# A change to a kernel

A Trainium2 kernel in raw Bass. Each change is traced through the code before it is run; then its result is given, and at the end why.

## The inputs

From the reference program:

~~~python
D_MODEL = 1024
BATCH = 1
SEQ = 256
DEPTH = 2
CTX_LEN = 256
GRID_W = 64
EPS = 1e-6
BR_WIDTH = D_MODEL // 2
N_BRANCH = 3
DA_SUB = 64
DA_VDIM = 2 * DA_SUB
DA_HEADS = BR_WIDTH // DA_VDIM
DA_QK = DA_HEADS * 2 * DA_SUB
BLOCK_Q = 128
ROPE_BASE = 10000.0
ROPE_NF = DA_SUB // 4
HY_WIDTH = BR_WIDTH
HY_SHORT = 3
HY_BANDS = 16
HY_EMB = 1 + 2 * HY_BANDS
HY_HIDDEN = 64
HY_TARGET = 1e-2
HY_FAST_DECAY = 0.3
HY_SLOW_DECAY = 1.5
HY_MIN_DECAY = math.log(HY_TARGET) / HY_SLOW_DECAY
HY_MAX_DECAY = math.log(HY_TARGET) / HY_FAST_DECAY
GM_WIDTH = BR_WIDTH
GM_GROUPS = 8
GM_CHUNK = 128
COL_K = 0
COL_V = COL_K + DA_QK
COL_Q = COL_V + BR_WIDTH
COL_GA = COL_Q + DA_QK
COL_HY = COL_GA + BR_WIDTH
COL_GB = COL_HY + 3 * HY_WIDTH
COL_GM = COL_GB + BR_WIDTH
COL_GC = COL_GM + 2 * GM_WIDTH
COL_MG = COL_GC + BR_WIDTH
COL_END = COL_MG + N_BRANCH * D_MODEL
DEPTH_2 = 1
HEAD_DIM = 64
ROPE_DIM = HEAD_DIM // 4
ROPE_THETA = 500000.0
NORM_EPS = 1e-6
ATTN_SCALE = HEAD_DIM ** -0.5
def setup_inputs(seed=0):
    out = dict(first_inputs(seed))
    for name, value in second_inputs(seed + 1).items():
        if name != "x":
            out[name + "_2"] = value
    return out
def setup_inputs(seed=0):
    import zlib
    import numpy as np
    out = dict(_drawn_inputs(seed))
    spreads = {}
    factors = {'ada_b': 2.77,
     'da_lambda': 6.628,
     'da_subln': 5.5,
     'hy_short_b': 3.892,
     'gm_ln_g': 8.0,
     'gm_ln_b': 8.0,
     'gm_bs': 3.044,
     'nsa_q_gain_2': 6.534,
     'nsa_kc_gain_2': 8.0,
     'nsa_ks_gain_2': 8.0,
     'nsa_kw_gain_2': 8.0,
     'nsa_pe_k_2': 8.0,
     'nsa_pe_v_2': 3.997,
     'moba_q_gain_2': 6.482,
     'moba_k_gain_2': 7.4,
     'g_ple_2': 3.849}
    for name, (base, spread) in spreads.items():
        noise = np.random.default_rng([zlib.crc32(name.encode()), seed]).standard_normal(out[name].shape)
        drawn = base * np.exp(spread * noise) if base else spread * noise
        out[name] = __import__('jax').numpy.asarray(drawn.astype(out[name].dtype))
    for name, factor in factors.items():
        out[name] = (out[name] * factor).astype(out[name].dtype)
    return out
~~~

## The kernel

This version passes the check below. Parts that the changes do not touch are left out, as marked.

~~~python
import math
import numpy as np
import concourse.bass as bass
from concourse import mybir
F32 = mybir.dt.float32
F32R = mybir.dt.float32r
I32 = mybir.dt.int32
ACT = mybir.ActivationFunctionType
ALU = mybir.AluOpType
AXX = mybir.AxisListType.X
P = 128
D = 1024
KT = D // P
TOK = 256
ALL = 2 * TOK
BR = 512
BT = BR // P
# ... lines 18 to 21 left out
SPLIT = 4
# ... lines 23 to 25 left out
FILL = [1] * 7 + [2], [1] * 8
# ... lines 27 to 41 left out
NCMP = 15
# ... lines 43 to 59 left out
def pi_parts():
    parts, rest = [], TWO_PI
    for _ in range(3):
        scale = 2.0 ** (8 - math.ceil(math.log2(rest)))
        part = math.floor(rest * scale) / scale
# ... lines 65 to 74 left out
        self.t, self.kind, self.l, self.j, self.n, self.use = t, kind, l, j, n, use
def plan():
    tiles, extra, uses = [], {}, 0
# ... lines 78 to 192 left out
class Kernel:
# ... lines 194 to 198 left out
    def __init__(self, nc, ins, out):
        self.nc, self.ins, self.out = nc, ins, out
        self.tiles, self.extra = plan()
        self.first = {}
        for T in self.tiles:
            self.first.setdefault((T.kind, T.l), T.t)
        self.sems, self.count, self.table, self.dry = {}, {}, {}, True
        self.memory()
        M, G = self.M, self.G
        self.pair_banks = ((M[0], M[1], M[2]), (M[3], G[2], G[3]))
# ... lines 209 to 215 stand in the diff
            assert key not in self.table, key
            self.table[key] = (sem, self.count[sem])
            return None, 1
        assert self.table[key] == (sem, self.count[sem]), key
        return self.sems[sem], 1
    def at(self, *key):
        if self.dry:
            return None, 0
        sem, value = self.table[key]
        return self.sems[sem], value
# ... lines 226 to 255 left out
    def memory(self):
        nc, sb = self.nc, self.sb
        self.G = [nc.alloc_psum_tensor(f"gemm_bank{i}", [P, 512], F32) for i in range(4)]
        self.M = [nc.alloc_psum_tensor(f"misc_bank{i}", [P, 512], F32) for i in range(4)]
        self.raw = sb("raw", [P, RAW, 1024])
        self.whi = sb("whi", [P, SPLIT, 1024], F32R)
        self.wlo = sb("wlo", [P, SPLIT, 1024], F32R)
        self.x = sb("x", [P, KT, ALL])
        at = nc.sbuf_base
        self.halves = sb("halves", [P, KT, 2 * ALL], F32R)
        self.halves_f = nc.alloc_sbuf_tensor_at("halves_f", [P, KT, 2 * ALL], F32, offset=at)
        self.hhi, self.hlo = self.halves[:, :, 0:ALL], self.halves[:, :, ALL:2 * ALL]
        at = nc.sbuf_base
        self.arena = sb("arena", [P, 24, ALL])
        self.arena_r = nc.alloc_sbuf_tensor_at("arena_r", [P, 24, ALL], F32R, offset=at)
        at = nc.sbuf_base
        self.y = sb("y", [P, 12, ALL])
        self.y_r = nc.alloc_sbuf_tensor_at("y_r", [P, 12, ALL], F32R, offset=at)
        self.tmp = sb("tmp", [P, 5, ALL])
        self.shared = sb("shared", [P, 2048])
        self.stat = sb("stat", [P, 40])
# ... lines 277 to 283 left out
        self.lam_e = [sb(f"lam_e{l}", [P, 4]) for l in range(DEPTH)]
# ... lines 285 to 324 left out
        self.cos, self.sin = self.x[:, 6, TOK:ALL], self.x[:, 7, TOK:ALL]
# ... lines 326 to 358 left out
    def three(self, out, w_hi, w_lo, r_hi, r_lo, first, last):
        mm = self.pe.matmul
        mm(out, w_lo, r_hi, start=first, stop=False)
        mm(out, w_hi, r_lo, start=False, stop=False)
        return mm(out, w_hi, r_hi, start=False, stop=last)
    def pe_feature_joined(self, T, bank, hi, lo, begun=None):
# ... lines 365 to 372 left out
    def pe_bank(self, use):
        if use >= 4:
            self.pe.wait_ge(*self.at("evac", use - 4))
        return self.G[use % 4]
# ... lines 377 to 379 left out
            self.pe.wait_ge(*self.at("tile_lo", T.t))
# ... lines 381 to 385 left out
            m.then_inc(*self.mark("tile_used", "used", T.t))
# ... lines 387 to 389 left out
            self.pe.wait_ge(*self.at("tile_lo", T.t))
# ... lines 391 to 395 left out
            m.then_inc(*self.mark("tile_used", "used", T.t))
            self.pe_next += 1
    def pe_feature(self, T, bank, hi, lo, begun=None, col=0):
# ... lines 399 to 412 left out
    def pe_tiles(self, n):
        for _ in range(n):
            self.pe_tile(self.tiles[self.pe_next])
            self.pe_next += 1
    def pe_tile(self, T):
# ... lines 418 to 424 left out
            pe.wait_ge(*self.at("tile_lo", T.t))
# ... lines 426 to 442 left out
        elif kind in ("k", "q", "hy", "gu", "gate", "esel", "zc", "head", "wout", "wout2", "pgate"):
# ... lines 444 to 447 left out
        elif kind in ("v", "gv", "vm", "vsg"):
            ntt, width = T.n // P, 280 if kind == "vsg" else 512
            order = [(i, kk) for i in range(ntt) for kk in range(2)] if j == 3 else [(i, kk) for kk in range(2) for i in range(ntt)]
            for i, kk in order:
# ... lines 452 to 454 left out
                if T.l:
                    tk = slice(i % 2 * P, (i % 2 + 1) * P)
                    h_hi, h_lo = self.hi(k, i // 2)[:, tk], self.lo(k, i // 2)[:, tk]
                else:
                    tk = slice(i * P, (i + 1) * P)
# ... lines 460 to 474 left out
        elif kind == "cmp":
            which, g = j
# ... lines 477 to 516 left out
        m.then_inc(*self.mark("tile_used", "used", T.t))
# ... lines 518 to 523 left out
        elif (l, g) in self.BESIDE:
# ... lines 525 to 543 left out
    def pe_sum(self, stage, k, n, first=None, last=None):
# ... lines 545 to 548 left out
        first, last = k == 0 if first is None else first, k == KT - 1 if last is None else last
        self.pe.wait_ge(*self.at("sq", stage, k))
        self.pe.matmul(self.sum_bank.get(stage, self.M[0])[:, 0:n], self.c["mean_all"], self.tmp[:, k % 2, 0:n], start=first, stop=last).then_inc(*self.mark("pe_sum", "summed", stage, k))
    def pe_pooled(self, stage, n):
        bank = self.sum_bank.get(stage, self.M[0])[:, 0:n]
# ... lines 554 to 581 left out
        for part in range(2):
# ... lines 583 to 606 left out
        for part in range(2):
# ... lines 608 to 624 left out
    def pe_quad(self):
        pe, n = self.pe, 0
        tiles = self.tiles[FRONT:FRONT + 4]
        for step, (i, k) in enumerate(QUAD):
            T = tiles[i]
            s, c = T.t % SPLIT, slice(k * P, (k + 1) * P)
            if k == 0:
                pe.wait_ge(*self.at("tile_lo", T.t))
                self.pe_bank(T.use)
# ... lines 634 to 636 left out
            m = self.three(self.G[T.use % 4][:, 0:T.n], self.whi[:, s, c], self.wlo[:, s, c], self.hhi[:, k, 0:T.n], self.hlo[:, k, 0:T.n], k == 0, k == KT - 1)
            if k == KT - 1:
                m.then_inc(*self.mark("tile_used", "used", T.t))
            if step in QUAD_ADA:
                self.pe_tiles(2)
            elif step == QUAD_HIDDEN:
                self.pe_hidden(0, 1)
            elif step in QUAD_TURN:
                self.pe_turn(*ASIDE[QUAD_TURN.index(step)])
        assert self.pe_next == FRONT
        self.pe_next += 4
    def rows(self, l, g):
        return self.front_rows if (l, g) in self.FRONT_GROUPS else self.late_rows
    def half(self, s):
        return slice(s * TOK, (s + 1) * TOK)
# ... lines 652 to 658 stand in the diff
            if k == 0:
                self.pe.wait_ge(*self.at("tile_lo", T.t))
                self.pe_bank(T.use)
            if k == n:
                self.pe.wait_ge(*self.at("h", 1, 0, k))
                n += 1
# ... lines 665 to 670 stand in the diff
        if side == 0:
            self.pe.wait_ge(*self.at("tile_lo", T.t))
            self.pe_bank(T.use)
# ... lines 674 to 677 left out
        if side:
            m.then_inc(*self.mark("tile_used", "used", T.t))
    def pe_cross_step(self, T, k, side):
        w, s = slice(k * P, (k + 1) * P), T.t % SPLIT
        return self.three(self.G[T.use % 4][:, self.half(side)], self.whi[:, s, w], self.wlo[:, s, w], self.hi(k, side), self.lo(k, side), k == 0, k == KT - 1)
    def pe_cross(self):
# ... lines 684 to 692 stand in the diff
        self.pe_next += 12
    def pe_first(self):
        self.pe_quad()
# ... lines 696 to 702 left out
    def units(self, l):
        parts = [(0, 0, ALL)] if l else [(0, 0, ALL), (TOK, TOK, TOK)]
        return [(part, h, i) for part in parts for h in range(HEADS) for i in range(2)]
    def pe_scores(self, l, u):
        (q_off, k_off, nkeys), h, i = self.units(l)[u]
        pe, q = self.pe, slice(q_off + i * P, q_off + (i + 1) * P)
        if u:
            pe.wait_ge(*self.at("exp", l, u - 1, 1))
        for m in range(2):
            r = slice(m * 64, (m + 1) * 64)
            mm = pe.matmul(self.M[m][:, 0:nkeys], self.Q[r, h, q], self.K[r, h, k_off:k_off + nkeys], start=True, stop=True)
        mm.then_inc(*self.mark("pe_att", "scores", l, u))
    def pe_attention(self, l):
        pe, units = self.pe, self.units(l)
# ... lines 717 to 722 left out
        for u in range(n):
# ... lines 724 to 735 left out
            pe.wait_ge(*self.at("weights", l, u))
# ... lines 737 to 740 left out
            m.then_inc(*self.mark("pe_att", "w_turned", l, u))
# ... lines 742 to 762 left out
        pe.wait_ge(*self.at("exp", l, n - 1, 1))
# ... lines 764 to 780 left out
    def pe_conv(self, l):
        pe, seqs = self.pe, 1 if l else 2
        hy, ut, freq = self.arena[:, 0:12, :], self.arena[:, 12:16, :], self.freq
# ... lines 784 to 787 left out
        for s in range(seqs):
            for t in range(2):
                b = self.M[(2 * s + t) % 4]
                for c in range(BT):
# ... lines 792 to 794 left out
        pe.wait_ge(*self.at("ut", l, 2 * seqs - 1))
        for s in range(seqs):
            if s:
                pe.wait_ge(*self.at("conv_y", l, s - 1, BT - 1))
# ... lines 799 to 805 stand in the diff
                for par in range(2):
                    pe.matmul(b[:, par * P:(par + 1) * P], freq[:, par, ch], self.idft[:, 2 * par, :], start=True, stop=False)
# ... lines 808 to 814 stand in the diff
        for t in range(ntt):
            self.pe_tiles(LN_FILL[l][t])
            if l == 0 and t == 2:
                self.pe_turn(1, 2)
            pe.wait_ge(*self.at("ln", l, t))
            if t == 0:
                pe.wait_ge(*self.landed(f"gm_ws{l}"))
                pe.wait_ge(*self.at("conv_y", l, 0 if l else 1, BT - 1))
            for j in range(BT):
                for g in range(2):
                    half = slice(g * 64, g * 64 + 64)
                    m = pe.matmul(self.M[t][half, j * P:(j + 1) * P], vt[:, t, j * P + g * 64:j * P + g * 64 + 64], self.gm_ws[:, 2 * j + g, :], start=True, stop=True, tile_position=(0, g * 64))
            m.then_inc(*self.mark("pe_gmlp", "mix", l, t))
    def pe_block1(self, l):
# ... lines 829 to 831 left out
        self.pe_tiles(1)
        self.pe_tiles(len(ROPE))
        if l == 0:
# ... lines 835 to 841 stand in the diff
            self.pe_turn(1, 3)
        self.pe_tiles(6 + (24 if l else 36))
        for o in range(KT):
# ... lines 845 to 907 left out
        tiles = ((j, 6), (j, 7), (8 + j, 12 + j))
# ... lines 909 to 933 left out
        pe, mm, bank, n = self.pe, self.pe.matmul, self.pair_banks[p % 2][0], i + 1
# ... lines 935 to 1041 left out
        self.pe_next = 0
# ... lines 1043 to 1054 left out
    def act_hi(self):
        t, act = self.act_next, self.act
        if t < len(self.tiles) and self.tiles[t].kind != "ada":
            act.wait_ge(*self.raw_landed(t))
            if t >= FRONT + SPLIT:
                held = t - SPLIT
                while held > FRONT + SPLIT and self.tiles[held].kind == "ada":
                    held -= SPLIT
                act.wait_ge(*self.at("used", held))
            act.activation(self.whi[:, t % SPLIT, :], self.raw_tile(t), ACT.Copy).then_inc(*self.mark("tile_hi", "tile_hi", t))
        self.act_next += 1
    def act_tiles(self, n, split=True):
        for _ in range(n):
            if split:
                self.act_hi()
            self.act_tile(self.tiles[self.act_done])
            self.act_done += 1
    def act_tile(self, T):
# ... lines 1073 to 1090 left out
        elif kind in ("k", "q", "zc"):
# ... lines 1092 to 1094 left out
        elif kind in ("v", "gv", "vm", "vsg"):
# ... lines 1096 to 1115 left out
        elif kind == "gate":
# ... lines 1117 to 1122 left out
            act.activation(self.arena_r[:, slot, 0:n], th, ACT.Copy, scale=0.5).then_inc(*self.mark("act_gate", "gate_hi", l, j))
        elif kind == "esel":
            act.wait_ge(*self.at("used", T.t))
            act.activation(self.kept(j), b[:, 0:n], ACT.Tanh, scale=0.5).then_inc(*self.mark("act_evac", "evac", T.use))
        elif kind == "sel":
            act.wait_ge(*self.at("used", T.t))
            act.wait_ge(*self.at("evac", T.use - 2))
            e = T.use % 4
            act.activation(self.tmp[:, e % 2, 0:n], self.M[e][:, 0:n], ACT.Tanh, scale=0.5).then_inc(*self.mark("act_sel", "sel_tanh", T.use))
# ... lines 1132 to 1135 left out
        elif kind == "wout":
            act.wait_ge(*self.at("used", T.t))
# ... lines 1138 to 1143 left out
        elif kind == "head":
            act.wait_ge(*self.at("used", T.t))
            if j >= 2:
                act.wait_ge(*self.at("head_ms", j - 2))
            act.activation(self.Z[:, self.SLOTS[j], :], b[:, 0:TOK], ACT.Identity, bias=self.c["zero"], scale=self.c["head_gain"][:, j:j + 1]).then_inc(*self.mark("act_head", "head_z", j))
            act.activation(self.tmp[:, 0, (j % 2) * TOK:(j % 2 + 1) * TOK], b[:, 0:TOK], ACT.Square).then_inc(*self.mark("act_evac", "evac", T.use))
            self.also("head_zsq", j)
        elif kind == "cmp" and j[1] == 3:
            act.wait_ge(*self.at("used", T.t))
            act.activation(self.cmp_rows, b[0:2 * NCMP, 0:256], ACT.Tanh, scale=0.5)
            act.activation(self.cmp_lin, b[0:2 * NCMP, 0:256], ACT.Copy).then_inc(*self.mark("act_evac", "evac", T.use))
        elif kind == "bgate":
            act.wait_ge(*self.at("used", T.t))
            act.activation(self.bsel[j], self.G[j % 2][:, 0:TOK], ACT.Tanh, scale=0.5).then_inc(*self.mark("act_evac", "evac", T.use))
        elif kind == "up" and j[1] == 1:
            for o in range(2):
                k = 2 * j[0] + o
                act.wait_ge(*self.at("up_sum", k))
                act.activation(self.hi(k, 0), self.acc2[:, k, :], ACT.Copy, scale=0.5).then_inc(*self.mark("act_half", "up_hi", k))
        elif kind == "wout2":
# ... lines 1164 to 1167 left out
            act.activation(self.hi(j, 1), self.x[:, j, 0:TOK], ACT.Copy, scale=self.c["g_ffn"][:, j:j + 1]).then_inc(*self.mark("act_half", "hn_hi", "g_ffn", j))
        elif kind == "ffg":
# ... lines 1170 to 1173 left out
            act.wait_ge(*self.at("used", T.t))
            act.activation(self.tmp[:, 3 + T.use % 2, 0:TOK], self.M[T.use % 4][:, TOK:ALL], ACT.Copy).then_inc(*self.mark("act_ffn", "ffg_low", j))
            act.wait_ge(*self.at("ffn_g", j))
            act.activation(self.tmp[:, T.use % 2, TOK:ALL], self.tmp[:, T.use % 2, 0:TOK], ACT.Tanh, scale=0.5).then_inc(*self.mark("act_ffn", "ffn_tanh", j))
        elif kind == "ffu":
            th = self.tmp[:, T.use % 2, TOK:ALL]
            act.wait_ge(*self.at("used", T.t))
            act.activation(self.tmp[:, 3 + T.use % 2, TOK:ALL], b[:, TOK:ALL], ACT.Copy).then_inc(*self.mark("act_ffn", "ffu_low", j))
            act.wait_ge(*self.at("ffn_mul", j))
            act.activation(self.ah[:, j, :], th, ACT.Copy, scale=0.5).then_inc(*self.mark("act_ffn", "ffn_hi", j))
        elif kind == "pgate":
            act.wait_ge(*self.at("evac", T.use))
            act.activation(self.y[:, j, 0:TOK], self.y[:, j, 0:TOK], ACT.Tanh, scale=0.5).then_inc(*self.mark("act_ple", "ple_tanh", j))
    def act_beside(self, l, g):
        T = next(T for T in self.tiles if T.kind == "ada" and T.l == l and T.j == (g, 3))
        self.act.wait_ge(*self.at("used", T.t))
# ... lines 1190 to 1193 left out
    def act_down_low(self, i):
        if i >= 2:
            self.act.wait_ge(*self.at("down_r", self.DORDER[i - 2]))
        self.act.activation(self.tmp[:, 3 + i % 2, TOK:ALL], self.out_banks[self.DORDER[i]][:, TOK:ALL], ACT.Copy).then_inc(*self.mark("act_down", "down_low", i))
    def act_merged(self, l, k, n):
        self.act.activation(self.mh[:, k, 0:n], self.y[:, k, 0:n], ACT.Copy, scale=0.5).then_inc(*self.mark("act_half", "merged_hi", l, k))
    def kept(self, k):
        return self.arena[:, k if k < KT else k + 8, TOK:ALL]
    def act_hidden(self, l, s):
        self.act.wait_ge(*self.at("hid_arg", l, s))
        self.act.activation(self.hid(l), self.tmp[0:64, 3, TOK:ALL], ACT.Sin).then_inc(*self.mark("act_filter", "hid", l, s))
    def act_tap_sq(self, l):
        act, (taps, sq, _) = self.act, self.tap_rows(l)
        act.wait_ge(*self.at("taps", l))
        for n in range(4):
            act.activation(sq[:, n, :], taps[:, n, :], ACT.Square).then_inc(*self.mark("act_filter", "tap_sq", l, n))
    def act_tap_root(self, l):
        self.act.wait_ge(*self.at("tap_norm", l))
        self.act.activation(self.hy_rs[:], self.M[l][:, 0:BT], ACT.Sqrt, bias=self.c["zero"]).then_inc(*self.mark("act_filter", "tap_root", l))
    def act_kern(self, l, part):
        self.act.wait_ge(*self.at("spec_mm", l, 2 * part + 1))
        self.act.activation(self.odd[:, part, :], self.spec_bank(l, 2 * part + 1)[:, :], ACT.Copy).then_inc(*self.mark("act_filter", "kern_odd", l, part))
# ... lines 1216 to 1230 left out
        self.act_tiles(8, split=False)
# ... lines 1232 to 1234 left out
        self.act_tiles(1, split=False)
# ... lines 1236 to 1240 left out
        for part in range(2):
# ... lines 1242 to 1244 left out
    def act_exps(self, l, u):
        nkeys, c = self.units(l)[u][0][2], 10 * (u % 2)
        self.act.wait_ge(*self.at("maxima", l, u))
        for m in range(2):
            self.act.activation(self.tmp[:, m, 0:nkeys], self.M[m][:, 0:nkeys], ACT.Exp, bias=self.stat[:, c + 2 + m:c + 3 + m], scale=0.125, accum_out=self.stat[:, c + 4 + m:c + 5 + m]).then_inc(*self.mark("act_exp", "exp", l, u, m))
    def act_attention(self, l):
        act, units = self.act, self.units(l)
# ... lines 1252 to 1254 left out
        for u in range(n):
# ... lines 1256 to 1261 left out
            act.wait_ge(*self.at("w_turned", l, u))
# ... lines 1263 to 1265 left out
            if l:
                self.act_tiles(FILL[1][u])
            elif u % 2:
                self.act_tiles(1, split=False)
# ... lines 1270 to 1279 left out
        act.activation(self.tmp[:, 2, 0:P], self.M[0][:, 0:P], ACT.Sqrt, bias=self.c["eps"]).then_inc(*self.mark("act_att", "head_root", l))
    def act_conv(self, l):
        act, seqs = self.act, 1 if l else 2
        self.act_tiles(2)
        for i in range(2 * seqs):
# ... lines 1285 to 1301 stand in the diff
        act, ntt = self.act, 2 if l else 4
        moments, roots = self.ln_moments(ntt)
        if l == 0:
            self.act_hi()
        act.wait_ge(*self.at("ln_var", l, ntt - 1))
        act.activation(roots, moments[:, :, 1], ACT.Sqrt, bias=self.c["eps"]).then_inc(*self.mark("act_gmlp", "ln_root", l))
        for t in range(ntt - 1):
            self.act_tiles(LN_FILL[l][t])
        if l == 0:
            self.act_tiles(1, split=False)
        self.act_tiles(LN_FILL[l][-1] - (l == 0))
    def act_h(self):
        for k in range(KT):
            if k == KT // 2:
                self.act_tiles(8, split=False)
# ... lines 1317 to 1320 left out
            self.act.activation(self.hhi[:, k, :], t, ACT.Copy).then_inc(*self.mark("act_half", "h_hi", 0, k))
# ... lines 1322 to 1324 left out
        for l in range(DEPTH):
            self.act.wait_ge(*self.at("lam_sum", l))
            self.act.activation(self.lam_e[l][:, 0:2], self.lam_e[l][:, 0:2], ACT.Exp).then_inc(*self.mark("act_mod", "lam_exp", l))
# ... lines 1328 to 1346 left out
    def act_cross_root(self, stage, s):
        self.act.activation(self.tmp[:, 2, self.half(s)], self.M[0][:, self.half(s)], ACT.Sqrt, bias=self.c["eps"]).then_inc(*self.mark("act_root", "root", stage, s))
    def act_cross_h(self, s):
        for k in range(KT):
            self.act.wait_ge(*self.at("h_sum", 1, s, k))
            self.act.activation(self.hi(k, s), self.tmp[:, (0, 1, 3, 4)[k % 4], self.half(s)], ACT.Identity, bias=self.mods[1][:, k, s:s + 1]).then_inc(*self.mark("act_half", "h_hi", 1, s, k))
            if s == 0 and k == 3:
                self.act_beside(*CROSS_ADA)
    def act_cross(self):
# ... lines 1356 to 1374 left out
        self.act_tiles(4, split=False)
# ... lines 1376 to 1378 left out
    def act_block1(self, l):
        act, n = self.act, TOK if l else ALL
        if l:
            self.act_tiles(1, split=False)
# ... lines 1383 to 1386 left out
            self.act_first()
            self.act_tiles(4)
        if l == 0:
# ... lines 1390 to 1409 stand in the diff
            if l == 0 and o == 6:
                self.act_tap_sq(1)
        if l == 0:
# ... lines 1413 to 1418 left out
    def act_pair(self, which, z):
        act = self.act
        for g in range(2):
# ... lines 1422 to 1427 stand in the diff
        use = self.extra["turn", which]
        self.act.wait_ge(*self.at("cmp_turned", which))
        hid, to = self.G[use % 4][:, 0:4 * NCMP].rearrange("p (o n) -> p o n", o=2), self.cmp_hid[:]
        if which == "v":
            hid, to = hid.unsqueeze(2).broadcast_to([P, 2, 4, 2 * NCMP]), self.cmp_every
        self.act.activation(to, hid, ACT.Copy, scale=0.5).then_inc(*self.mark("act_evac", "evac", use))
        self.also("hid2", which)
# ... lines 1435 to 1441 left out
    def act_pair_exps(self, p):
        i, j = divmod(p, 4)
        act, st = self.act, self.pair_stat[p % 2]
        for ab in range(2):
            act.wait_ge(*self.at("maxima2", p, ab))
            for kind in range(3):
                c = 3 * ab + kind
                m = act.activation(self.E[:, ab, kind, 0:P * (i + 1)], self.score(p, ab, kind), ACT.Exp, bias=st[:, c:c + 1], scale=self.factor[:, i, j, ab, kind:kind + 1], accum_out=st[:, 6 + c:7 + c])
# ... lines 1450 to 1454 left out
    def act_block2(self):
        act, b, kc, kc_r = self.act, self.M[1], self.kc_t[:, 0, 0:NCMP], self.kc_t[:, 1, 0:NCMP]
        self.act_root(("res", 1), TOK)
        self.act_hn("g_mix")
        act.activation(self.mask[:, 0:P], self.ident, ACT.Copy, scale=0.0)
        act.activation(self.mask[:, P:2 * P], self.c["causal"], ACT.Copy).then_inc(*self.mark("act_half", "mask"))
# ... lines 1461 to 1470 stand in the diff
        act.activation(kc, b[:, 0:NCMP], ACT.Copy)
        act.activation(kc_r, b[:, 0:NCMP], ACT.Square).then_inc(*self.mark("act_cmp", "kc_sq"))
        self.act_tiles(4 + 2)
# ... lines 1474 to 1478 left out
        act.activation(self.hr, self.M[0][0:32, 0:TOK], ACT.Sqrt, bias=self.c["eps"][0:32, :])
        act.activation(kc_r, b[:, 0:NCMP], ACT.Sqrt, bias=self.c["eps"]).then_inc(*self.mark("act_head", "hr_root"))
# ... lines 1481 to 1503 left out
        act.wait_ge(*self.at("used", self.act_done - 1))
        for i in range(2):
            self.act_down_low(i)
        for i, o in enumerate(self.DORDER):
# ... lines 1508 to 1510 left out
            act.activation(self.hi(o, 0), self.x[:, o, 0:TOK], ACT.Copy, scale=self.c["g_ple"][:, o:o + 1]).then_inc(*self.mark("act_half", "hn_hi", "g_ple", o))
# ... lines 1512 to 1516 left out
    def scalar_program(self):
# ... lines 1518 to 1523 left out
        act.activation(self.cond_w[:], self.cond, ACT.Tanh, scale=0.5).then_inc(*self.mark("act_mod", "cond_tanh"))
# ... lines 1525 to 1529 left out
    def own(self, ins):
        self.dve_steps += 1
        ins.then_inc(*self.mark("dve_own", "own", self.dve_steps))
        self.dve.wait_ge(*self.at("own", self.dve_steps))
    def dve_rstd(self, stage, n):
        self.dve.wait_ge(*self.at("root", stage))
        self.dve.reciprocal(self.tmp[:, 2, 0:n], self.tmp[:, 2, 0:n]).then_inc(*self.mark("dve_rstd", "rstd", stage))
        self.dve.wait_ge(*self.at("rstd", stage))
    def dve_lo(self):
        t, dve = self.dve_next, self.dve
        if t < len(self.tiles) and self.tiles[t].kind != "ada":
            dve.wait_ge(*self.at("tile_hi", t))
            dve.tensor_tensor(self.wlo[:, t % SPLIT, :], self.raw_tile(t), self.whi[:, t % SPLIT, :].bitcast(F32), ALU.subtract).then_inc(*self.mark("tile_lo", "tile_lo", t))
        self.dve_next += 1
    def dve_tiles(self, n, split=True):
        for _ in range(n):
            if split:
                self.dve_lo()
            self.dve_tile(self.tiles[self.dve_done])
            self.dve_done += 1
    def dve_tile(self, T):
# ... lines 1551 to 1578 left out
        elif kind == "term" and l and 4 * j[0] + j[1] < KEPT_SEL:
            dve.wait_ge(*self.at("used", T.t))
# ... lines 1581 to 1594 left out
        elif kind == "up":
            pair, br = j
            dve.wait_ge(*self.at("used", T.t))
            for o in range(2):
                k = 2 * pair + o
                dst = self.tmp[:, o, 0:TOK] if br else self.acc2[:, k, :]
                dve.scalar_tensor_tensor(dst, self.bsel[br * 8 + k], 1.0, self.G[(T.use + o) % 4][:, 0:TOK], ALU.add, ALU.mult).then_inc(*self.mark("dve_evac", "evac", T.use + o))
# ... lines 1602 to 1608 left out
        elif kind == "wout2":
            dve.wait_ge(*self.at("used", T.t))
# ... lines 1611 to 1631 left out
        elif kind == "pgate":
            if j == 0:
                self.dve_rstd("g_ple", TOK)
            dve.wait_ge(*self.at("used", T.t))
# ... lines 1636 to 1656 left out
        bank = self.turn_bank(l, g) if aside else self.G[self.extra["ada", l, g] % 4]
# ... lines 1658 to 1698 left out
    def dve_tap_rs(self, l):
        self.dve.wait_ge(*self.at("tap_root", l))
        self.dve.reciprocal(self.hy_rs[:], self.hy_rs[:]).then_inc(*self.mark("dve_filter", "hy_rs", l))
# ... lines 1702 to 1708 left out
        for part, k in enumerate((self.kre, self.kim)):
# ... lines 1710 to 1726 left out
    def dve_normed(self, a, b):
        for k in range(a, b):
            self.dve.tensor_tensor(self.arena[:, 12 + k, :], self.x[:, k, :], self.tmp[:, 2, :], ALU.mult).then_inc(*self.mark("dve_x", "normed", k))
# ... lines 1730 to 1740 left out
        self.dve_tiles(FRONT, split=False)
# ... lines 1742 to 1744 left out
    def dve_lambdas(self):
        v = self.dve
        for l in range(DEPTH):
# ... lines 1748 to 1750 left out
            v.tensor_scalar(e[:, 3:4], e[:, 2:3], -(0.8 - 0.6 * math.exp(-0.3 * l)), None, ALU.add).then_inc(*self.mark("dve_mod", "lam", l))
    def dve_first(self):
        self.dve_tiles(2, split=False)
# ... lines 1754 to 1761 left out
    def dve_trig(self, i, part):
        v, arg, k = self.dve, self.tmp[:, 3, 0:TOK], self.tmp[:, 4, 0:TOK]
        if part == 0:
            v.wait_ge(*(self.at("trig", 0) if i else self.landed("pos")))
            self.own(v.tensor_copy(k, self.pos[:]))
            self.own(v.tensor_scalar(arg, k, self.c["inv_freq"], None, ALU.mult))
            self.dve_turns(arg, k, 4096.0)
        else:
            self.dve_sine(arg, k, shift=0.0 if i else math.pi / 2).then_inc(*self.mark("dve_filter", "trig_arg", i))
# ... lines 1771 to 1779 left out
    def dve_maxima(self, l, u):
        v, nkeys, c, st = self.dve, self.units(l)[u][0][2], 10 * (u % 2), self.stat
        v.wait_ge(*self.at("scores", l, u))
# ... lines 1783 to 1788 stand in the diff
        v.wait_ge(*self.at("lam", l))
# ... lines 1790 to 1809 stand in the diff
            elif u:
                self.dve_tiles(2, split=False)
                self.dve_tiles(1)
# ... lines 1813 to 1816 left out
        if l == 0:
            self.dve_tiles(2, split=False)
# ... lines 1819 to 1825 left out
        v.reciprocal(r, r).then_inc(*self.mark("dve_att", "head_r", l))
        self.dve_tiles(1)
        for h in range(HEADS):
            yh = self.y[:, h, 0:nt]
            v.wait_ge(*self.at("head_spread", l, h))
            v.scalar_tensor_tensor(yh, yh, self.subg[l][:], self.M[1 + h % 2][:, 0:nt], ALU.mult, ALU.mult).then_inc(*self.mark("dve_att", "head_out", l, h))
    def dve_conv(self, l):
        v, seqs = self.dve, 1 if l else 2
        n = seqs * TOK
        hy, freq, t = self.arena[:, 0:12, :], self.freq, self.tmp[:, 0:2, :]
        yre, yim = hy[:, 8:10, :], hy[:, 10:12, :]
        v.wait_ge(*self.at("evac", self.tiles[self.first["hy", l] + 11].use))
# ... lines 1838 to 1843 stand in the diff
                v.wait_ge(*self.at("inv", l, s - 1, BT - 1))
            for part in range(2):
                even, odd = self.M[2 * part][:, :], self.odd[:, part, :]
# ... lines 1847 to 1853 left out
                m.then_inc(*self.mark("dve_conv", "split", l, s, part))
# ... lines 1855 to 1857 left out
            v.wait_ge(*self.at("split", l, s, 0))
            v.tensor_tensor(yre, re, self.kre, ALU.mult)
            v.wait_ge(*self.at("split", l, s, 1))
# ... lines 1861 to 1873 left out
            for c in range(BT):
                yb = self.y[:, 4 + c, o]
                v.wait_ge(*self.at("inv", l, s, c))
                v.wait_ge(*self.at("biased", l, c))
# ... lines 1878 to 1887 left out
    def dve_gmlp(self, l):
        v, st, ntt, early = self.dve, self.stat, 2 if l else 4, 1 if l else 2
# ... lines 1890 to 1917 left out
    def dve_lambda(self, l):
# ... lines 1919 to 1923 left out
        v.tensor_scalar(self.subg[l][:], self.c[f"subln{l}"], 0.2 + 0.6 * math.exp(-0.3 * l), None, ALU.mult).then_inc(*self.mark("dve_mod", "lam_sum", l))
# ... lines 1925 to 1931 left out
    def dve_mod_half(self, part):
# ... lines 1933 to 1935 left out
        bias = self.c["ada_b0"][:, 0:16].rearrange("p (a k) -> p a k", a=2)[:, :, half].unsqueeze(3).broadcast_to([P, 2, 4, 2])
# ... lines 1937 to 1958 left out
    def dve_h_lo(self, k):
        v = self.dve
        v.wait_ge(*self.at("h_hi", 0, k))
        v.tensor_tensor(self.hlo[:, k, :], self.tmp[:, (0, 1, 3, 4)[k % 4], :], self.hhi[:, k, :].bitcast(F32), ALU.subtract).then_inc(*self.mark("dve_half", "h", 0, k))
# ... lines 1963 to 2000 left out
    def dve_cross_rstd(self, stage, s):
        r = self.tmp[:, 2, self.half(s)]
        self.dve.wait_ge(*self.at("root", stage, s))
        self.dve.reciprocal(r, r).then_inc(*self.mark("dve_rstd", "rstd", stage, s))
# ... lines 2005 to 2037 left out
    def dve_block1(self, l):
        v, n = self.dve, TOK if l else ALL
        if l:
            self.dve_tiles(10, split=False)
# ... lines 2042 to 2051 left out
                self.dve_turned(*CROSS_ADA)
                self.dve_mod_gate(1)
            self.dve_tiles(1)
        if l == 0:
# ... lines 2056 to 2076 stand in the diff
                self.dve_taps(1)
                self.dve_tap_sd(1)
                self.dve_mod(1)
# ... lines 2080 to 2088 left out
    def dve_compress(self, which):
        v, pe_t = self.dve, self.c[f"pe_{which}"]
        v.wait_ge(*self.at("cmp_pair", which))
        for g in range(2):
            for half in range(2):
                jj = slice(8 * half, 8 * half + 8)
                blocks = self.cmp_pair[:, g, 8 * half:8 * half + 8 * NCMP].rearrange("p (n b) -> p b n", b=8)
                m = v.tensor_tensor(self.cmp_X[:, jj, g * NCMP:(g + 1) * NCMP], blocks, pe_t[:, jj].unsqueeze(2).broadcast_to([P, 8, NCMP]), ALU.add)
        m.then_inc(*self.mark("dve_cmp", "cmp_x", which))
        v.wait_ge(*self.at("cmp_hi", which))
        v.scalar_tensor_tensor(self.cmp_xl[:], self.cmp_X, 1.0, self.cmp_xh[:].bitcast(F32), ALU.mult, ALU.subtract).then_inc(*self.mark("dve_cmp", "cmp_lo", which))
# ... lines 2100 to 2110 left out
    def dve_cmp_scores(self):
        v, E, top = self.dve, self.Ec, self.cmp_stat[:, 0, :]
        by_row = E.rearrange("p (i h) n -> p i h n", i=2)
        scale = self.factor[:, :, :, :, 3].rearrange("p i j a -> p i (j a)").unsqueeze(3).broadcast_to([P, 2, 8, NCMP])
        v.wait_ge(*self.at("cmp_scores"))
        v.tensor_tensor(by_row, self.M[1][:, 0:16 * NCMP].rearrange("p (i h n) -> p i h n", i=2, h=8), scale, ALU.mult).then_inc(*self.mark("dve_cmp", "cmp_read"))
# ... lines 2117 to 2124 left out
    def dve_pair_maxima(self, p):
        i, j = divmod(p, 4)
        v, st = self.dve, self.pair_stat[p % 2]
        causal = self.mask[:, P - P * i:2 * P]
        v.wait_ge(*self.at("scores2", p))
        for ab, order in enumerate((((0, 2), (1, 2), (0, 0), (0, 1)), ((1, 0), (1, 1))) if i else [[(ab, kind) for kind in range(3)] for ab in range(2)]):
# ... lines 2131 to 2135 left out
            v.scalar_tensor_tensor(b, b, -1.0, self.factor[:, i, j, ab, 0:3], ALU.mult, ALU.mult).then_inc(*self.mark("dve_att", "maxima2", p, ab))
    def dve_pair_weights(self, p):
        i, j = divmod(p, 4)
        v, st, nk = self.dve, self.pair_stat[p % 2], P * (i + 1)
# ... lines 2140 to 2144 left out
        for ab in range(2):
            e = self.E[:, ab, :, 0:nk]
            v.tensor_tensor(e, e, w[:, 3 * ab:3 * ab + 3].unsqueeze(2).broadcast_to([P, 3, nk]), ALU.mult).then_inc(*self.mark("dve_att", "w2", p, ab))
    def dve_pair_values(self, p):
# ... lines 2149 to 2151 left out
        v.tensor_copy(self.Y[:, :, j, i * P:(i + 1) * P], self.pair_banks[p % 2][0][:, 0:2 * P].rearrange("p (r q) -> p r q", r=2)).then_inc(*self.mark("dve_att", "y_pair", p))
# ... lines 2153 to 2166 left out
        v.wait_ge(*self.at("gates2"))
    def dve_block2(self):
        v, kc, kc_r, b = self.dve, self.kc_t[:, 0, 0:NCMP], self.kc_t[:, 1, 0:NCMP], self.M[1]
# ... lines 2170 to 2178 stand in the diff
        own = self.c["cmp_own"].rearrange("p (a h) -> p a h", a=2)
        for r in range(2):
            m = v.tensor_tensor(self.vc_blocks[:, r, :, :], every, own[:, r, :].unsqueeze(2).broadcast_to([8 * NCMP, 4, 64]), ALU.mult)
# ... lines 2182 to 2185 left out
        v.reciprocal(self.hr, self.hr).then_inc(*self.mark("dve_head", "hr"))
        self.own(v.reciprocal(kc_r, kc_r))
# ... lines 2188 to 2196 left out
        v.tensor_tensor(kc, kc, self.cos[:, 31::16], ALU.mult)
        self.own(v.tensor_tensor(rot, rot, self.sin[:, 31::16], ALU.mult))
# ... lines 2199 to 2224 left out
        v.reciprocal(total, total)
# ... lines 2226 to 2242 left out
        self.dve_tiles(2 * FT)
        self.dve_ffn_lo(FT - 1)
        v.wait_ge(*self.at("ple_hi"))
# ... lines 2246 to 2253 stand in the diff
                    v.wait_ge(*self.at("dacc", self.DORDER[i - 2]))
                t = self.tmp[:, 3 + i % 2, 0:TOK]
                v.wait_ge(*self.at("down_low", i))
# ... lines 2257 to 2259 left out
            if i >= 2:
                self.dve_half("g_ple", self.DORDER[i - 2], 0)
        self.dve_half("g_ple", self.DORDER[-1], 0)
# ... lines 2263 to 2287 left out
    def gpsimd_program(self):
        pool, ins = self.pool, self.ins
        for l in range(DEPTH):
# ... lines 2291 to 2297 left out
            pool.wait_ge(*self.at("conv_y", l, 0 if l else 1, BT - 1))
# ... lines 2299 to 2315 left out
    def sync_program(self):
# ... lines 2317 to 2320 left out
        for t in [*range(first), *range(FRONT, second), *range(first, FRONT), *range(second, len(self.tiles))]:
            if first <= t < FRONT:
                sp.wait_ge(*self.at("used", t - LANDINGS))
            elif t >= second:
                sp.wait_ge(*self.at("used" if self.tiles[t - RAW].kind == "ada" else "tile_lo", t - RAW))
# ... lines 2326 to 2360 left out
    tiles = []
# ... lines 2362 to 2433 left out
    tiles.append(np.stack(ups, axis=1).reshape(8, P, 1024))
# ... lines 2435 to 2437 left out
    tiles.append(np.stack([g, u], axis=1).reshape(2 * FT, P, D))
# ... lines 2439 to 2505 left out
        packed, at = np.zeros((P, sum(c for _, _, c in parts)), f), 0
# ... lines 2507 to 2522 left out
~~~

## The check

Each version is built for the chip and then run in the instruction-level simulator with its race detector on. The run must end, and the outputs must be finite and agree with the reference within bounds. A version can fail by a data race, a semaphore race, a deadlock, NaN or inf, wrong values, a read of memory that it has not written, or a refusal by the build. The simulator fills memory that was never written with NaN and refuses most reads of bytes that still belong to an earlier tile.

## Change 1, to the kernel above

~~~diff
--- before.py
+++ after.py
@@ -209,7 +209,7 @@
         up, gate = self.tiles[self.first["ffu", 2]].use, self.tiles[self.first["pgate", 2]].use
         self.sum_bank = {"g_ffn": self.M[(up + 2) % 4], "g_ple": self.G[(gate + 3) % 4]}
         last = (gate + 3) % 4
-        self.DORDER = [last, 4, 5, 6, 7] + [o for o in range(4) if o != last]
+        self.DORDER = [4, last, 5, 6, 7] + [o for o in range(4) if o != last]
     def mark(self, sem, *key):
         self.count[sem] = self.count.get(sem, 0) + 1
         if self.dry:
@@ -652,7 +652,7 @@
     def pe_cross_sum(self, s, k):
         self.pe.wait_ge(*self.at("sq", ("res", 0, s), k))
         self.pe.matmul(self.M[0][:, self.half(s)], self.c["mean_all"], self.tmp[:, k % 2, self.half(s)], start=(k == 0), stop=(k == KT - 1)).then_inc(*self.mark("pe_sum", "summed", ("res", 0, s), k))
-    def pe_cross_queries(self, tiles):
+    def pe_cross_queries(self, tiles, last_ada):
         n = 0
         for step, (i, k) in enumerate(QUAD):
             T = tiles[i]
@@ -665,6 +665,8 @@
             m = self.pe_cross_step(T, k, 0)
             if k == KT - 1:
                 m.then_inc(*self.mark("tile_used", "used", T.t))
+            if step == 5:
+                self.pe_tile(last_ada)
             if step in CROSS_SUMS:
                 self.pe_cross_sum(1, CROSS_SUMS.index(step))
     def pe_cross_keys(self, T, side, lead):
@@ -684,9 +686,9 @@
         queries, moving, keys = (self.tiles[self.pe_next + 4 * i:self.pe_next + 4 * i + 4] for i in range(3))
         for k in range(KT):
             self.pe_cross_sum(0, k)
-        for T in moving:
+        for T in moving[:3]:
             self.pe_tile(T)
-        self.pe_cross_queries(queries)
+        self.pe_cross_queries(queries, moving[3])
         for i, side in CROSS_KEYS:
             self.pe_cross_keys(keys[i], side, (i, side) == (0, 1))
         self.pe_turn(*CROSS_ADA)
@@ -799,7 +801,9 @@
             for part in range(2):
                 for par in (1, 0):
                     pe.matmul(self.M[2 * part + par][:, :], self.dft[:, par, part * P:(part + 1) * P], ut[:, 2 * s + par, :], start=True, stop=True).then_inc(*self.mark("pe_conv", "fwd", l, s, part, par))
-            self.pe_tiles(4 if l else 2)
+            self.pe_tiles(5 if l else 2)
+            if s + 1 < seqs:
+                self.pe_rows(self.tiles[self.pe_next], 0, 4)
             pe.wait_ge(*self.at("spec", l, s))
             for c in range(BT):
                 b, ch = self.M[c], slice(c * P, (c + 1) * P)
@@ -808,7 +812,17 @@
                     m = pe.matmul(b[:, par * P:(par + 1) * P], freq[:, 2 + par, ch], self.idft[:, 2 * par + 1, :], start=False, stop=True)
                 m.then_inc(*self.mark("pe_conv", "inv", l, s, c))
             if s + 1 < seqs:
-                self.pe_tiles(1)
+                self.pe_rows(self.tiles[self.pe_next], 4, 8)
+    def pe_rows(self, T, a, b):
+        s = T.t % SPLIT
+        if a == 0:
+            self.pe.wait_ge(*self.at("tile_lo", T.t))
+        for kk, i in [(kk, i) for kk in range(2) for i in range(4)][a:b]:
+            k, c, tk = 2 * T.j + kk, slice(kk * 512, kk * 512 + 512), slice(i * P, (i + 1) * P)
+            m = self.three(self.G[(T.use + i) % 4][:, :], self.hhi[:, k, tk], self.hlo[:, k, tk], self.whi[:, s, c], self.wlo[:, s, c], k == 0, k == KT - 1)
+        if b == 8:
+            m.then_inc(*self.mark("tile_used", "used", T.t))
+            self.pe_next += 1
     def pe_gmlp(self, l):
         pe, ntt = self.pe, 2 if l else 4
         vt = self.arena[:, 20:24, :]
@@ -835,7 +849,7 @@
             self.pe_tiles(1)
         self.pe_attention(l)
         self.pe_conv(l)
-        self.pe_tiles(4 if l else 1)
+        self.pe_tiles(3 if l else 1)
         self.pe_gmlp(l)
         self.pe_tiles(2)
         if l == 0:
@@ -1285,17 +1299,19 @@
             act.wait_ge(*self.at("u_turned", l, i))
             act.activation(self.arena[:, 12 + i, :], self.M[i][:, :], ACT.Copy).then_inc(*self.mark("act_conv", "ut", l, i))
         self.act_tiles(1)
-        for c in range(BT):
-            act.activation(self.y[:, 4 + c, 0:seqs * TOK], self.arena[:, 4 + c, 0:seqs * TOK], ACT.Identity, bias=self.c["zero"], scale=self.c[f"hy_bias{l}"][:, c:c + 1]).then_inc(*self.mark("act_conv", "biased", l, c))
+        self.act_hi()
         for s in range(seqs):
             for part in range(2):
                 act.wait_ge(*self.at("fwd", l, s, part, 1))
                 if s:
                     act.wait_ge(*self.at("split", l, s - 1, part))
                 act.activation(self.odd[:, part, :], self.M[2 * part + 1][:, :], ACT.Copy).then_inc(*self.mark("act_conv", "odd", l, s, part))
+            if s == 0:
+                for c in range(BT):
+                    act.activation(self.y[:, 4 + c, 0:seqs * TOK], self.arena[:, 4 + c, 0:seqs * TOK], ACT.Identity, bias=self.c["zero"], scale=self.c[f"hy_bias{l}"][:, c:c + 1]).then_inc(*self.mark("act_conv", "biased", l, c))
             self.act_tiles(4 if l else 2)
-            if s + 1 < seqs:
-                self.act_tiles(1)
+            if l or s + 1 < seqs:
+                self.act_tiles(1, split=False)
     def ln_moments(self, ntt):
         return self.stat[:, 20:20 + 2 * ntt].rearrange("p (t v) -> p t v", v=2), self.stat[:, 28:28 + ntt]
     def act_gmlp(self, l):
@@ -1390,20 +1406,18 @@
             self.act_tiles(1)
         self.act_attention(l)
         self.act_conv(l)
-        self.act_tiles(4 if l else 1)
+        self.act_tiles(3 if l else 1)
         self.act_gmlp(l)
         act.wait_ge(*self.at("gm_y", l, 1 if l else 3))
-        if l:
-            for i, n_tiles in enumerate((16, 8)):
-                self.act_tiles(n_tiles)
-                act.wait_ge(*self.at("trig_arg", i))
-                act.activation((self.cos, self.sin)[i], self.tmp[:, 3, 0:TOK], ACT.Sin).then_inc(*self.mark("act_filter", "trig", i))
-        self.act_tiles(8 if l else 44)
+        self.act_tiles(32 if l else 44)
         act.wait_ge(*self.at("evac", self.tiles[self.act_done - 1].use))
         self.act_merged(l, KT - 1, n)
         for o in range(KT):
-            if o == 5 - 4 * l:
+            if o == 5:
                 act.activation(self.stat[:, 38:39], self.c["eps"], ACT.Sqrt, bias=self.c["zero"])
+            if l and o in (2, 4):
+                act.wait_ge(*self.at("trig_arg", o // 2 - 1))
+                act.activation((self.cos, self.sin)[o // 2 - 1], self.tmp[:, 3, 0:TOK], ACT.Sin).then_inc(*self.mark("act_filter", "trig", o // 2 - 1))
             self.act_tiles(3 if l == 0 and o in WOUT_ADA else 1)
             if l == 0 and o in (1, 3):
                 self.act_hidden(1, o // 2)
@@ -1422,6 +1436,8 @@
             for par in range(2):
                 m = act.activation(self.cmp_pair[par * 64:par * 64 + 64, g, :], self.Z[g * 64:g * 64 + 64, z, par::2], ACT.Copy)
         m.then_inc(*self.mark("act_cmp", "cmp_pair", which))
+    def act_pair_round(self, which):
+        act = self.act
         act.wait_ge(*self.at("cmp_x", which))
         act.activation(self.cmp_xh[:], self.cmp_X, ACT.Copy).then_inc(*self.mark("act_cmp", "cmp_hi", which))
     def act_cmp_turn(self, which):
@@ -1461,10 +1477,15 @@
         self.act_tiles(2)
         act.wait_ge(*self.at("evac", self.tiles[self.act_done - 1].use))
         self.act_pair("k", 4)
-        self.act_tiles(3 + 4)
+        self.act_pair_round("k")
+        self.act_tiles(3 + 3)
+        self.act_tiles(1, split=False)
+        self.act_hi()
         act.wait_ge(*self.at("used", self.tiles[self.act_done - 1].t))
+        self.act_tiles(1)
         self.act_pair("v", 5)
-        self.act_tiles(2)
+        self.act_tiles(1)
+        self.act_pair_round("v")
         self.act_cmp_turn("k")
         self.act_tiles(1)
         act.wait_ge(*self.at("kc_mm"))
@@ -1783,6 +1804,16 @@
         v.tensor_reduce(st[:, c:c + 1], self.M[0][:, 0:nkeys], AXX, ALU.max, negate=True)
         self.own(v.tensor_reduce(st[:, c + 1:c + 2], self.M[1][:, 0:nkeys], AXX, ALU.max, negate=True))
         v.tensor_scalar(st[:, c + 2:c + 4], st[:, c:c + 2], 0.125, None, ALU.mult).then_inc(*self.mark("dve_att", "maxima", l, u))
+    def dve_weights(self, l, u):
+        v, st, units = self.dve, self.stat, self.units(l)
+        nkeys, c = units[u][0][2], 10 * (u % 2)
+        v.wait_ge(*self.at("exp", l, u, 1))
+        self.own(v.reciprocal(st[:, c + 6:c + 8], st[:, c + 4:c + 6]))
+        v.tensor_tensor(st[:, c + 7:c + 8], st[:, c + 7:c + 8], self.lam_e[l][:, 3:4], ALU.mult)
+        self.own(v.tensor_scalar(self.tmp[:, 0, 0:nkeys], self.tmp[:, 0, 0:nkeys], st[:, c + 6:c + 7], None, ALU.mult))
+        if u:
+            v.wait_ge(*self.at("w_turned", l, u - 1))
+        v.scalar_tensor_tensor(self.tmp[:, 2, 0:nkeys], self.tmp[:, 1, 0:nkeys], st[:, c + 7:c + 8], self.tmp[:, 0, 0:nkeys], ALU.mult, ALU.add).then_inc(*self.mark("dve_att", "weights", l, u))
     def dve_attention(self, l):
         v, st, units = self.dve, self.stat, self.units(l)
         n = len(units)
@@ -1790,20 +1821,17 @@
         self.dve_maxima(l, 0)
         self.dve_tiles(1)
         for u in range(n):
-            nkeys, c = units[u][0][2], 10 * (u % 2)
-            v.wait_ge(*self.at("exp", l, u, 1))
-            self.own(v.reciprocal(st[:, c + 6:c + 8], st[:, c + 4:c + 6]))
-            v.tensor_tensor(st[:, c + 7:c + 8], st[:, c + 7:c + 8], self.lam_e[l][:, 3:4], ALU.mult)
-            self.own(v.tensor_scalar(self.tmp[:, 0, 0:nkeys], self.tmp[:, 0, 0:nkeys], st[:, c + 6:c + 7], None, ALU.mult))
-            if u:
-                v.wait_ge(*self.at("w_turned", l, u - 1))
-            v.scalar_tensor_tensor(self.tmp[:, 2, 0:nkeys], self.tmp[:, 1, 0:nkeys], st[:, c + 7:c + 8], self.tmp[:, 0, 0:nkeys], ALU.mult, ALU.add).then_inc(*self.mark("dve_att", "weights", l, u))
+            if u == 0 or l == 0:
+                self.dve_weights(l, u)
             if l:
                 self.dve_tiles(FILL[0][u])
             if u + 1 < n:
                 self.dve_maxima(l, u + 1)
             if l:
-                self.dve_tiles(FILL[1][u])
+                self.dve_lo()
+                if u + 1 < n:
+                    self.dve_weights(l, u + 1)
+                self.dve_tiles(1, split=False)
             elif u % 2:
                 self.dve_lo()
                 self.dve_lo()
@@ -1838,6 +1866,7 @@
         for c in range(BT):
             v.tensor_tensor(hy[:, 4 + c, 0:n], hy[:, 4 + c, 0:n], hy[:, 8 + c, 0:n], ALU.mult).then_inc(*self.mark("dve_conv", "x1v", l, c))
         self.dve_tiles(2)
+        self.dve_lo()
         v.wait_ge(*self.at("kern", l, 1))
         for s in range(seqs):
             if s:
@@ -2056,21 +2085,21 @@
             self.dve_tiles(1)
         self.dve_attention(l)
         self.dve_conv(l)
-        self.dve_tiles(4 if l else 1)
+        self.dve_tiles(1, split=False)
+        if l:
+            self.dve_tiles(3)
         self.dve_gmlp(l)
         self.dve_tiles(2)
         if l == 0:
             self.dve_turned(1, 3)
-        if l:
-            for n_tiles, i, part in ((8, 0, 0), (2, 0, 1), (8, 1, 0), (2, 1, 1)):
-                self.dve_tiles(n_tiles)
-                self.dve_trig(i, part)
-        self.dve_tiles(10 if l else 42)
+        self.dve_tiles(30 if l else 42)
         self.dve_merged(l, KT - 1, n)
         for o in range(KT):
             self.dve_tiles(3 if l == 0 and o in WOUT_ADA else 1)
             if l == 0 and o in (0, 2):
                 self.dve_hidden(1, o // 2)
+            elif l and o < 4:
+                self.dve_trig(o // 2, o % 2)
             if l == 0 and o == 4:
                 self.dve_turned(1, 5)
             if l == 0 and o == 5:
@@ -2170,9 +2199,9 @@
         self.dve_hn("g_mix")
         self.dve_tiles(2)
         self.dve_compress("k")
-        self.dve_tiles(3 + 4)
+        self.dve_tiles(3 + 4 + 1)
         self.dve_compress("v")
-        self.dve_tiles(2 + 1 + 4 + 2 + 1 + 2)
+        self.dve_tiles(1 + 1 + 4 + 2 + 1 + 2)
         v.memset(self.kc_blocks[:], 0.0).then_inc(*self.mark("dve_cmp", "kc_zero"))
         v.wait_ge(*self.at("vc_mm"))
         every = b[0:8 * NCMP, P:P + 64].unsqueeze(1).broadcast_to([8 * NCMP, 4, 64])
@@ -2246,8 +2275,9 @@
         v.scalar_tensor_tensor(self.pl, self.ple, 1.0, self.ph.bitcast(F32), ALU.mult, ALU.subtract).then_inc(*self.mark("dve_half", "ple_lo"))
         self.dve_tiles(FT)
         v.wait_ge(*self.at("used", self.dve_done - 1))
-        self.dve_tiles(1)
         for i in range(KT + 1):
+            if i == 4:
+                self.dve_tiles(1)
             if i < KT:
                 o = self.DORDER[i]
                 if i >= 2:
~~~

### Trace

1. The hunks in order.
- `DORDER`: 4 and `last` swap; it indexes `out_banks`, `x`, `down_low`.
- `pe_cross_queries` gains `last_ada`, run after QUAD step 5; `pe_cross` runs only `moving[:3]` first.
- `pe_conv`: 5 tiles for l=1, and `pe_rows` splits one l=0 tile into halves around the inverse transform of s=0.
- `pe_block1`: 3 rather than 4 tiles for l=1.
- `act_conv`: an `act_hi` early, the `biased` writes moved after the first `odd` pair, later tiles with `split=False`.
- `act_block1`: 3 tiles, trig sines moved into the wout loop at o=2 and 4.
- `act_pair` is split into `act_pair` and `act_pair_round`; `act_block2` reorders.
- `dve_attention`: `dve_weights` is factored out and, for l=1, weights of u+1 come before the last fill tile.
- `dve_conv`: an extra `dve_lo`; `dve_block1`: one tile unsplit, trig moved to o<4.
- `dve_block2`: compress "v" one tile later; the down loop takes its tile at i=4.

2. Counts of tiles on PE, l=1. Before: conv 4 plus 4 in block1. After: 5 plus 3. Total 8 both. For l=0: before 2, 1, 2, then 1; after 2, `pe_rows` advancing `pe_next` by 1, 2, then 1. Equal.
ACT l=1: `act_conv` before 2+1+4, then 4; after 2+1+4+1, then 3. Equal. l=0: 2+1+2+1+2, then 1, unchanged. The `act_hi` lead: one extra in front, and one unsplit tile later per layer: l=0 at s=0, l=1 at s=0. Balanced.
DVE l=1: one extra `dve_lo`, one unsplit tile plus 3, so 4 tiles; l=0 one unsplit tile. Balanced.

3. Does the early `act_hi` deadlock? It waits `used` of t-4, where t is `act_next`. The normal lead of ACT is not printed, but the hi conversion comes before ACT waits on `fwd`. PE issues `fwd` after `u_turned`, then `pe_tiles`. At the `act_hi`, ACT has processed 3 conv tiles. The tile whose slot is reused must be used by PE without needing an ACT act later than this.
PE's order is conv turns, possibly tiles within the left-out lines 784 to 787, then `ut` wait, `fwd`, tiles. ACT's `act_tiles(1)` after ut suggests PE had consumed 3 tiles in the loop's left-out lines, or one after `fwd`. With a lead of L, hi's t is done+L, and held is done+L-4. For L=3 the next normal `act_hi` is of tile done+3, needing `used` of done-1, which ACT has evacuated. The extra one is the same call as the one that previously opened the next `act_tiles(4)`, so only `fwd` waits stand between. PE produces `fwd` independently of that unless the tile is behind it; held = done-1 is already used. It closes provided L is 3, and if L were 4 held = done must be used by PE, which has its tile after `fwd`. PE reaches that with `tile_lo` of an earlier tile and `ut` already marked. No edge leads back to ACT.

4. Can `pe_rows` hang? Tile T is kind "v" or "gv" at l=0, four banks of all G: `(T.use + i) % 4`. The first half, rows 0 to 4, is kk=0 over four i. Lines:
`if a == 0: self.pe.wait_ge(*self.at("tile_lo", T.t))`, and then matmuls into `G[(T.use + i) % 4]` with start when k == 0.
Ordinary tiles call `pe_bank`, waiting `evac` of use-4. Is a wait needed? For a "v" tile of j>0 the banks already hold a partial sum of the same group, and k==0 cannot start. If T.j is 0, `start` would overwrite banks whose evacuations must be awaited. The order line in `pe_tile`: for j == 3, i outer; else kk outer. `pe_rows` uses kk outer, so T.j is meant not to be 3. With j 0, a `pe_bank` would be required.

5. Which tile is it? In l=0 the plan's "gv" order is not printed. After the attention of l=0 come `pe_conv` 2+..., then `pe_tiles(1)` and then `pe_gmlp`, whose `ln` needs the gv result. The gv group is four tiles, j=0..3, each 512 columns wide with kk pairs. In conv: ACT tiles 2, 1, 2, 1, 2, then 1. The last one before `gmlp` must finish or follow gv. ACT evacuates gv at j=3. Conv after `hy`: gu tiles 0..3 and gv 0..3 add up to 8, or a smaller set; conv+1 tiles are 2+1+2+1+2+1 = 9 on ACT. DVE `dve_conv` waits evac of tile `self.first["hy", l] + 11`. If the ninth is gate and gv ends at the eighth, then the sixth is j=1; if gv ends at the ninth, the sixth is j=0. `dve_gmlp` has `early` 2 for l=0 and `LN_FILL` follows; the left-out lines decide. The change's author wrote `k == 0` into the expression, copied from the general form, which does not decide it.

6. The bank state mid-tile. Between the halves, the inverse transform writes `M[c]`, not G, so no clash with open groups in G arises. Each G bank has one group; `start` clears only its own bank. The Trainium skill's PSUM page states that `first_mm` clears bits over the bank it writes only. Other turn uses of G lie outside this span. The release is attached to the last matmul, `tile_used`, and MATMULs complete in program order per the TensorE page, so slot release holds.

7. The `fwd` reads of ACT and `biased`. `biased` moves after `odd` of s=0. It writes `y[4+c]`, reading `arena[4+c]`, which are hy's middle quarter. DVE writes `hy[:, 4 + c, 0:n]` with `x1v`: `v.tensor_tensor(hy[:, 4 + c], hy[:, 4 + c], hy[:, 8 + c], mult)`. Is x1v before biased? The `biased` input is the product x1·v, marked `x1v`, turned by PE to `ut`; ACT waited `u_turned` for all i, which PE did after `x1v`. Order closes. Readers wait: `v.wait_ge(*self.at("biased", l, c))` in DVE. Does DVE write hy[4+c] again before? yre is `hy[:, 8:10]`, yim `hy[:, 10:12]`; freq is separate and unprinted. `kre` waits lie apart. `biased` semaphore order on act_conv is in program order both ways, the table being recomputed.
DVE's `odd` waits now come earlier than `biased`, no cycle: DVE needs `biased` only after `inv`.

8. `dve_attention` at l=1. Before: weights u, FILL[0], maxima u+1, FILL[1]=1 tile. After: `dve_lo`, weights u+1, one unsplit tile. `dve_weights(u+1)` waits `exp` u+1 on ACT, and `w_turned` u on PE. ACT after `w_turned` u does `act_tiles(FILL[1][u])`, and exps u+1 stands in lines 1256 to 1261 ahead of the `w_turned` wait, or after it. ACT's tile may wait on `used` only. `tmp[:, 0]` written by weights u+1 follows `exp` u+1; `tmp[:, 2]` is guarded by `w_turned`. Does PE's w_turned u depend on a DVE tile now behind? PE's fill ahead of `scores` u+1 needs a bank evacuated by a tile done earlier; the last tile of the round was previously behind maxima u+1. ACT's fill for u comes after `w_turned` in the printed part, so exps u+1 either precede it or follow an ACT fill that depends on PE's `used`, which needs `tile_lo` already emitted by `dve_lo`. No cycle is visible.
At the last u: `dve_lo` and one unsplit tile, equal to before.

9. Trig at l=1. `dve_trig` writes `tmp[:, 3]` and `tmp[:, 4]`, 0:TOK, at o=0..3 in the wout loop. ACT sine of i at o=2, 4 before tile o. `dve_trig(1,0)` waits `trig` 0, which ACT does before its tile 2; DVE is after its tile 2, fine. ACT at o=2 needs `trig_arg` 0 after DVE tile 1. ACT at o=4 needs DVE tile 3. No cycle. Targets: `self.cos = self.x[:, 6, TOK:ALL]`, `x[:, 7, TOK:ALL]`; at l=1 the `x_new` adds write x only for 0:TOK as n is TOK. Users of tmp 3 in wout: squares use `tmp[:, k % 2]`, root `tmp[:, 2]`. The merge terms before used others; `dve_merged` precedes on DVE and ACT's `act_merged` precedes.
The Sqrt warm stays at `o == 5`, after the sine at 4.

10. `act_pair` and compress. `cmp_pair` "v" is written by ACT after `act_pair_round("k")`, whose `cmp_x` "k" wait proves DVE has read the "k" pair. `cmp_xh` "v" is written by `act_pair_round("v")`; PE's reads of `cmp_xh` "k" are closed by the `used` wait placed before one more tile, tile 2+6+1 as done. Before: used after 7 tiles, done-1 the same index. DVE's `cmp_X` "v" writes follow `cmp_pair` "v", after that wait. DVE counts 3+4+1 then 11: 19 as before with 7+12.
DVE's eighth tile precedes compress v, and ACT's is `act_tiles(1)` before act_pair v; `act_tiles(1)` then round v, total 9 both. Lead: one unsplit and an `act_hi` cancel.

11. The DORDER swap and the down tile at i=4. `act_down_low` for i≥2 waits `down_r` of DORDER[i-2]. The tile taken at i=4 is the first `pproj` tile; before, it came ahead of the loop. `out_banks[o]` for `last` is `G[(gate+3)%4]`, and `g_ple` sum goes there too, first issued with k=0, for o=DORDER[0]. With `last` second, PE's first `pe_sum` into that bank, at i=0 for o=4, must not overwrite down output of o=`last` before it is read at i=1. `pe_sum` waits only `sq` of o=4, whereas the reads of `last` end at its `down_r`. The lines that issue the sum for o=DORDER[0], within 935 to 1041, are left out; the square is marked in ACT's loop, 1512 to 1516, which could be delayed by a wait. As DVE trails by two (`dve_half` of DORDER[i-2]), the half stage does not gate the sum. If PE runs the sums in DORDER behind `sq` alone, the start matmul for o=4 can clear bank `last` while `down_low` and DVE still read o=`last`. `act_down_low(1)` is issued before the loop on ACT, but DVE's read of the 0:TOK half of that bank comes at i=1, unordered against `sq` of i=0. Previously `last` came first, so its `sq` followed its read by dataflow.

12. Forecast. Step 11 removes the visible ordering between the `g_ple` sum's first write of `G[last]` and the reading of that bank by DVE; the printed lines show no substitute wait. Step 5 leaves a lesser doubt over the bank wait. A race on the PSUM bank is the likeliest first failure.

Verdict before the run: it fails with a data race (chance of passing: 22 in 100).

### Result

The version failed with a data race.

~~~text
PsumBankConflict: PSUM bank conflict (core 0): PE WRITE(gemm_bank1) and the earlier Activation READ(gemm_bank1) both use PSUM bank 1, partitions 0-31, and nothing orders them: the earlier instruction is Activation instruction #178 and engine PE is only synchronized with Activation instructions through #177.
Prior Instruction I-9211 : ACT Activation wait:S[tile_used]>=58 out=[dt.float32@arena_set+8704:[[12288, 128], [1, 512]]] in=[dt.float32@gemm_bank1_set:[[512, 128], [1, 512]], 0, 1, 0] func=ActivationFunctionType.Gelu  update:S[act_evac]++1
Current Instruction I-1214 :  PE Matmult out=[dt.float32@gemm_bank1_set:[[512, 128], [1, 512]]] in=[dt.float32r@whi_set:[[4096, 128], [1, 512]], dt.float32r@halves_set+640:[[8192, 128], [1, 128]]] start_tensor_calc=True stop_tensor_calc=False tile_size=(128, 128) tile_position=(0, 0) 
~~~

## Trying a fix

Steps 4 and 5 found it: `pe_rows` starts `gemm_bank1` (k = 0, i = 1) without `pe_bank`, so nothing orders it after ACT #178, which reads that bank for Gelu into arena slot 17. Each row's first write must be ordered after its bank's evacuation. Step 11's sum is likely the same slip and needs `dacc` of `last`.

~~~diff
--- before.py
+++ after.py
@@ -548,4 +548,6 @@
             return
         first, last = k == 0 if first is None else first, k == KT - 1 if last is None else last
+        if stage == "g_ple" and first:
+            self.pe.wait_ge(*self.at("dacc", self.DORDER[1]))
         self.pe.wait_ge(*self.at("sq", stage, k))
         self.pe.matmul(self.sum_bank.get(stage, self.M[0])[:, 0:n], self.c["mean_all"], self.tmp[:, k % 2, 0:n], start=first, stop=last).then_inc(*self.mark("pe_sum", "summed", stage, k))
@@ -820,4 +822,6 @@
         for kk, i in [(kk, i) for kk in range(2) for i in range(4)][a:b]:
             k, c, tk = 2 * T.j + kk, slice(kk * 512, kk * 512 + 512), slice(i * P, (i + 1) * P)
+            if k == 0:
+                self.pe_bank(T.use + i)
             m = self.three(self.G[(T.use + i) % 4][:, :], self.hhi[:, k, tk], self.hlo[:, k, tk], self.whi[:, s, c], self.wlo[:, s, c], k == 0, k == KT - 1)
         if b == 8:
~~~

The four waits cover the evacuations of uses `T.use - 4` to `T.use - 1`, so every bank is read before its new group starts. ACT must reach the last of those evacuations before PE's first half can end; an `act_hi` lead of four before the extra one would close a cycle, though three looks likelier. The `dacc` wait depends only on the first two rounds of the down loop. Faults in the other reordered parts may still be hidden. Chance of passing: 66 in 100.

The patched version passed the check.

The run confirms that the bank waits close the reported race without a deadlock; it was not run on a chip. The `dacc` wait is order that the message did not ask for, guessed from left-out lines. It stands on the path only where `first` is true for `g_ple`, and the pass does not prove step 11.

## Why change 1 failed

The rule that decides is the message's own: two engines' accesses to one PSUM bank, on the same partitions, must be ordered. The Trainium skill's PSUM page agrees, and gives `PSUM_COLLISION` and wrong data on a chip, so an overlap would harm a run there.

Before the change this tile ran through `self.pe_tiles(1)`, after the inverse transform; its bank wait is likely in the left-out lines of `pe_tile`.

The trace in hindsight. The outcome was reached by a wrong cause. Step 12 chose step 11, which it says "removes the visible ordering" on `G[last]`; the message names another access. Step 11 rested on left-out lines, and no run reported such a race. The patched version keeps the new `DORDER` but adds a wait there, so its pass alone does not settle that step.

Steps 4 and 5 had the true cause: with j 0, "a `pe_bank` would be required". Step 5 left j open between 0 and 1; the message settles j=0. Step 12 is wrong that this is "a lesser doubt": it is the reported fault.

Step 7's "middle quarter" is false: `hy` rows 4 to 7 of 12 are the middle third. Step 9's "stays at `o == 5`" is false for l=1: the old condition `o == 5 - 4 * l` put the Sqrt at o=1 there, so the change moves it. Step 1 is wrong that `DORDER` indexes `down_low`: that mark is keyed by i. Steps 3, 6 and 8 also rested partly on unprinted lines, and the passing run raised nothing there.

To carry over. When a matmul tile is moved out of a general routine into its own split loop, check, bank by bank, that the first matmul into each reused PSUM bank is still ordered after that bank's last evacuation, by its own wait or by an earlier one that covers it.
